# A change to a kernel

A Trainium2 kernel in raw Bass. Each change is traced through the code before it is run; then its result is given, and at the end why.

## The inputs

From the reference program:

~~~python
D_MODEL = 1024
BATCH = 1
SEQ = 512
DEPTH = 1
CHUNK = 64
N_BACK = 8
BAND = (N_BACK + 1) * CHUNK
N_HEADS = 8
HEAD_DIM = 64
ATTN_WIDTH = N_HEADS * HEAD_DIM
REL_CLIP = 256
SG_BLOCK = 128
SG_GROUPS = 4
SG_WIDTH = 512
SG_GROUP_DIM = SG_WIDTH // SG_GROUPS
IN_WIDTH = 3 * ATTN_WIDTH + 2 * SG_WIDTH + 2 * D_MODEL
N_EXPERTS = 32
TOP_K = 4
D_FF = D_MODEL
SWIGLU_LIMIT = 7.0
SWIGLU_ALPHA = 1.702
MOE_BLOCK = 128
EPS = 1e-6
kernel_name = "chunked_attn_gmlp_gated_moe_block"
_drawn_inputs = setup_inputs
def setup_inputs(seed: int = 0) -> dict:
    key = jax.random.key(seed)
    ks = jax.random.split(key, 24)
    f32 = jnp.float32
    def nrm(k, shape, scale):
        return jax.random.normal(k, shape, f32) * scale
    return {
        "x": nrm(ks[0], (BATCH, SEQ, D_MODEL), 1.0),
        "norm1_g": 1.0 + nrm(ks[1], (DEPTH, D_MODEL), 0.02),
        "w_in": nrm(ks[2], (DEPTH, D_MODEL, IN_WIDTH), D_MODEL ** -0.5),
        "q_norm_g": 1.0 + nrm(ks[3], (DEPTH, HEAD_DIM), 0.02),
        "k_norm_g": 1.0 + nrm(ks[4], (DEPTH, HEAD_DIM), 0.02),
        "rel_bias": nrm(ks[5], (DEPTH, N_HEADS, 2 * REL_CLIP + 1), 0.5),
        "sg_ln_g": 1.0 + nrm(ks[6], (DEPTH, SG_WIDTH), 0.02),
        "sg_ln_b": nrm(ks[7], (DEPTH, SG_WIDTH), 0.02),
        "sg_w": nrm(ks[8], (DEPTH, SG_GROUPS, SG_BLOCK, SG_BLOCK), SG_BLOCK ** -0.5),
        "sg_b": 1.0 + nrm(ks[9], (DEPTH, SG_GROUPS, SG_BLOCK), 0.02),
        "w_branch_a": nrm(ks[10], (DEPTH, ATTN_WIDTH, D_MODEL), ATTN_WIDTH ** -0.5),
        "w_branch_b": nrm(ks[11], (DEPTH, SG_WIDTH, D_MODEL), SG_WIDTH ** -0.5),
        "w_out": nrm(ks[12], (DEPTH, D_MODEL, D_MODEL), D_MODEL ** -0.5),
        "norm2_g": 1.0 + nrm(ks[13], (DEPTH, D_MODEL), 0.02),
        "router_w": nrm(ks[14], (DEPTH, D_MODEL, N_EXPERTS), D_MODEL ** -0.5),
        "router_b": nrm(ks[15], (DEPTH, N_EXPERTS), 0.01),
        "w_gate_up": nrm(ks[16], (DEPTH, N_EXPERTS, D_MODEL, 2 * D_FF), D_MODEL ** -0.5),
        "b_gate_up": nrm(ks[17], (DEPTH, N_EXPERTS, 2 * D_FF), 0.01),
        "w_down": nrm(ks[18], (DEPTH, N_EXPERTS, D_FF, D_MODEL), D_FF ** -0.5),
        "b_down": nrm(ks[19], (DEPTH, N_EXPERTS, D_MODEL), 0.01),
    }
def setup_inputs(seed=0):
    import zlib
    import numpy as np
    out = dict(_drawn_inputs(seed))
    spreads = {}
    factors = {'q_norm_g': 3.838,
     'k_norm_g': 4.602,
     'sg_ln_g': 2.678,
     'sg_ln_b': 8.988,
     'sg_b': 2.817,
     'b_gate_up': 8.0,
     'b_down': 8.0,
     'router_b': 3.766}
    for name, (base, spread) in spreads.items():
        noise = np.random.default_rng([zlib.crc32(name.encode()), seed]).standard_normal(out[name].shape)
        drawn = base * np.exp(spread * noise) if base else spread * noise
        out[name] = jnp.asarray(drawn.astype(out[name].dtype))
    for name, factor in factors.items():
        out[name] = (out[name] * factor).astype(out[name].dtype)
    return out
~~~

## The kernel

This version passes the check below. Parts that the changes do not touch are left out, as marked.

~~~python
from contextlib import ExitStack
import concourse.bass as bass
from concourse import mybir
ALU = mybir.AluOpType
ACT = mybir.ActivationFunctionType
AX_X = mybir.AxisListType.X
F32 = mybir.dt.float32
I32 = mybir.dt.int32
U32 = mybir.dt.uint32
P = 128
SLOTS = 12
CHUNK = 2048
REG = 2048
NEG = -1e30
def block_kernel(nc, x, norm1_g, w_in, q_norm_g, k_norm_g, rel_bias, sg_ln_g, sg_ln_b, sg_w, sg_b,
                 w_branch_a, w_branch_b, w_out, norm2_g, router_w, router_b,
                 w_gate_up, b_gate_up, w_down, b_down, out):
    _, S, D = x.shape
    H, REL = rel_bias.shape[1:]
    DH = q_norm_g.shape[1]
    G = sg_w.shape[1]
    SGW = sg_ln_g.shape[1]
    AW = H * DH
    E = router_w.shape[2]
    FF = w_down.shape[2]
    TOPK = 4
    CLIP = (REL - 1) // 2
    LIMIT, ALPHA, EPS = 7.0, 1.702, 1e-6
    T = S // P
# ... lines 30 to 36 stand in the diff
    UNITS = 8 + 4 + 8 + 8 + 4
    U_BASE, B_BASE, A_BASE, O_BASE = 8, 12, 20, 28
# ... lines 39 to 48 left out
    for kind, base, col in (("b", B_BASE, gb0), ("a", A_BASE, ga0)):
        for half in range(2):
# ... lines 51 to 73 left out
    h2_rows = nc.dram_tensor("h2_rows", (S, D), F32, kind="Internal").ap()
    rel_rows = nc.dram_tensor("rel_rows", (H, 5 * P), F32, kind="Internal").ap()
    gu_rows = w_gate_up.rearrange("l e k n -> (l e k) n")
    down_rows = w_down.rearrange("l e k n -> (l e k) n")
    out_rows = out.rearrange("b s d -> (b s) d")
    x_rows = x.rearrange("b s d -> (b s) d")
    with ExitStack() as ctx:
        def sb(name, shape, dt=F32):
            return ctx.enter_context(nc.sbuf_tensor(name, shape, dt))
        def sem(name):
            return ctx.enter_context(nc.semaphore(name))
        ring = sb("ring", [P, SLOTS, CHUNK])
        work = sb("work", [P, 13 * REG])
        def region(r, off, n):
            return work[:, r * REG + off:r * REG + off + n]
# ... lines 89 to 92 left out
        x2 = region(2, 0, 2 * REG).rearrange("p (t d) -> p t d", t=T)
# ... lines 94 to 98 left out
        relM = region(9, 0, 1024).rearrange("p (b n) -> p b n", b=2)
        srow = region(9, 1024, 1024).rearrange("p (b n) -> p b n", b=2)
# ... lines 101 to 107 stand in the diff
        ln_b = region(12, 512, 512)
# ... lines 109 to 118 left out
        TE = T * E
        logits, chosen, weight, hit, before, place_a = (
            rt[:, n * TE:(n + 1) * TE].rearrange("p (t e) -> p t e", t=T) for n in range(6))
# ... lines 122 to 134 left out
        col_code = rt[0:E, 1164:1165]
# ... lines 136 to 156 stand in the diff
        mean = sb("mean", [P, 8])
        smax = sb("smax", [P, 2])
        nmax = sb("nmax", [P, 2])
        ssum = sb("ssum", [P, 2])
        rsum = sb("rsum", [P, 2])
# ... lines 162 to 169 stand in the diff
        PJ = ctx.enter_context(nc.psum_tensor("PJ", [P, 2, 1024], F32))
        SBK = ctx.enter_context(nc.psum_tensor("SBK", [P, 2, 512], F32))
        TT = ctx.enter_context(nc.psum_tensor("TT", [P, 1024], F32))
        PT, PV = TT[:, 0:512], TT[:, 512:1024]
        YD = SBK[:, :, :].rearrange("p b n -> p (b n)")
        arrived = [sem(f"arrived{j}") for j in range(SLOTS)]
        x_in = [sem(f"x_in{t}") for t in range(T)]
        rows_in, bias_in, sgw_in, rel_in_s, ln_in = (sem(n) for n in
            ("rows_in", "bias_in", "sgw_in", "rel_in_s", "ln_in"))
        rel_stored, relM_in, x_again, late_in = (sem(n) for n in ("rel_stored", "relM_in", "x_again", "late_in"))
        pool_made = sem("pool_made")
# ... lines 181 to 183 left out
        bias_turned, bias_ready = sem("bias_turned"), sem("bias_ready")
# ... lines 185 to 199 left out
        x2_ready, x2_sq, x2_var, x2_std, h2_ready = (sem(n) for n in
            ("x2_ready", "x2_sq", "x2_var", "x2_std", "h2_ready"))
        h2_stored, out_stored = sem("h2_stored"), sem("out_stored")
        h2_turned, h2T_ready, logits_ready = sem("h2_turned"), sem("h2T_ready"), sem("logits_ready")
        top_ready, top_exp, chosen_ready, counted = (sem(n) for n in
            ("top_ready", "top_exp", "chosen_ready", "counted"))
        extra_cols, extra_base, extra_hot, extra_ready, routed = (sem(n) for n in
# ... lines 207 to 228 stand in the diff
            return eng.value_load(table[0:1, bass.ds(at, 1)], min_val=0, max_val=most)
        block = ctx.enter_context(nc.Block())
        @block.sync
        def _(sp):
            for t in range(T):
                sp.dma_start(xin[:, t, :], x_rows[t * P:(t + 1) * P, :]).then_inc(x_in[t], 16)
            for c, (kind, col, _) in enumerate(chunks):
                if c >= SLOTS:
                    sp.wait_ge(unit_ready, chunks[c - SLOTS][2])
                if kind == "in":
                    src, n = w_in[0, :, col:col + PAIRC], PAIRC
                elif kind == "o":
                    src, n = w_out[0, :, col:col + PAIRC], PAIRC
                else:
                    src, n = (w_branch_a if kind == "a" else w_branch_b)[0, :, col:col + 512], 512
                sp.dma_start(ring[:, slot(c), :].rearrange("p (k n) -> p k n", n=n),
# ... lines 245 to 251 stand in the diff
                if j < KD:
                    sp.dma_start(ring[:, j, :], gu_rows[bass.ds(e * D + j * P, P), :]).then_inc(arrived[j], 16)
# ... lines 254 to 257 left out
            for j in range(SLOTS):
                sp.wait_ge(unit_ready, chunks[DENSE - SLOTS + j][2])
                expert_chunk(0, j)
# ... lines 261 to 266 stand in the diff
                    used(i - 1, j)
                    expert_chunk(i, j)
            sp.wait_ge(routed, 1)
            n_extra = load(sp, NX_AT, EXTRA)
# ... lines 271 to 279 left out
        def _(pool):
            made = [0]
            def link(ins):
                made[0] += 1
                ins.then_inc(pool_made, 1)
                pool.wait_ge(pool_made, made[0])
# ... lines 286 to 298 left out
            nc.gpsimd.affine_select(out=sgw_rows, in_=sgw_rows, compare_op=ALU.is_ge, fill=0.0, base=0,
                                    pattern=[[0, G], [-1, P]], channel_multiplier=1).then_inc(sgw_masked, 1)
            pool.wait_ge(rel_stored, 16)
            pool.wait_ge(wT_ready, 1)
            for h in range(H):
                if h >= 2:
                    pool.wait_ge(smax_ready, T * (h - 1))
                src = bass.AP(rel_rows.tensor, h * 5 * P, [[1, P], [1, 4 * P]])
                pool.dma_start(relM[:, h % 2, :], src).then_inc(relM_in, 16)
# ... lines 308 to 348 stand in the diff
            with pool.Fori(1, E) as i:
                n, nn = load(pool, i + N_AT, S), load(pool, i + (N_AT + 1), S)
                gather(nn, i + 1)
                scatter(n, i)
# ... lines 353 to 374 stand in the diff
            def link(ins):
                made[0] += 1
                ins.then_inc(act_chain, 1)
                act.wait_ge(act_chain, made[0])
            act.dma_start(rows[0:KD, :], norm1_g.rearrange("l (k p) -> (l k) p", p=P)).then_inc(rows_in, 16)
            for r, g in ((KD, q_norm_g), (KD + 1, k_norm_g)):
                for half in range(2):
                    act.dma_start(rows[r:r + 1, half * DH:(half + 1) * DH], g[0:1, :]).then_inc(rows_in, 16)
            act.dma_start(sgw_rows, sg_w[0].rearrange("g t s -> t g s")).then_inc(sgw_in, 16)
# ... lines 384 to 391 stand in the diff
                if t:
# ... lines 393 to 396 left out
            link(nc.scalar.activation(rstd[:, 0:T], stat[:, 0:T], ACT.Sqrt, bias=eps[:, 0:1], scale=1.0 / D))
# ... lines 398 to 404 stand in the diff
            for u in range(4):
# ... lines 406 to 410 left out
                nc.scalar.activation(scratch, PJ[:, u % 2, :], ACT.Square).then_inc(qk_sq, 1)
# ... lines 412 to 477 left out
            nc.scalar.activation(rstd[:, 0:T], stat[:, 0:T], ACT.Sqrt, bias=eps[:, 0:1],
                                 scale=1.0 / D).then_inc(x2_std, 1)
            for t in range(T):
                act.wait_ge(h2_turned, t + 1)
                nc.scalar.activation(h2T[:, :, t * P:(t + 1) * P],
                                     PJ[:, t % 2, :].rearrange("p (k n) -> p k n", k=KD), ACT.Copy).then_inc(h2T_ready, 1)
            for t in range(T):
                act.wait_ge(top_ready, 1)
# ... lines 486 to 525 stand in the diff
        @block.vector
        def _(dve):
            made = [0]
            def link(ins):
                made[0] += 1
                ins.then_inc(dve_chain, 1)
                dve.wait_ge(dve_chain, made[0])
# ... lines 533 to 667 left out
                link(nc.vector.max_index(top_i[:, t, :], top[:, t, :], logits[:, t, :]))
# ... lines 669 to 675 stand in the diff
                if k == 0:
                    link(nc.vector.tensor_tensor(chosen, ie, idx, ALU.is_equal))
# ... lines 678 to 722 left out
            J = EXTRA + 1
            link(nc.vector.tensor_copy(table[0:1, XE_AT:XE_AT + J], SBK[0:1, 0, 16:16 + J]))
            link(nc.vector.tensor_copy(table[0:1, XB_AT:XB_AT + J], SBK[0:1, 0, 32:32 + J]))
# ... lines 726 to 806 stand in the diff
                    dve.nop()
        @block.tensor
        def _(pe):
            mm = nc.tensor.matmul
            def have(c):
                pe.wait_ge(arrived[slot(c)], 16 * uses(c))
            def wchunk(c, n):
                return ring[:, slot(c), :].rearrange("p (k n) -> p k n", n=n)
# ... lines 815 to 822 stand in the diff
            for g in range(G):
                last = nc.tensor.transpose(SBK[:, 1, g * P:(g + 1) * P], sgw_rows[:, g, :], ident[:])
            last.then_inc(sgw_turned, 1)
            for t in range(T):
# ... lines 827 to 829 left out
                for k in range(KD):
                    last = nc.tensor.transpose(PJ[:, t % 2, k * P:(k + 1) * P], xin[:, t, k * P:(k + 1) * P], ident[:])
# ... lines 832 to 979 left out
            J = EXTRA + 1
            for b in range(3):
                mm(SBK[0:1, 0, 16:16 + J], col_eb[:, 0:1], oh_x[:, b, :], start=(b == 0), stop=(b == 2))
            for b in range(3):
                for again in range(b + 1):
                    mm(SBK[0:1, 0, 32:32 + J], col_eb[:, 1:2], oh_x[:, b, :], start=(b == 0), stop=(b == 2 and again == b))
# ... lines 986 to 1076 stand in the diff
        'w_branch_a', 'w_branch_b', 'w_out', 'norm2_g', 'router_w', 'router_b',
        'w_gate_up', 'b_gate_up', 'w_down', 'b_down']
# ... lines 1079 to 1094 left out
~~~

## The check

Each version is built for the chip and then run in the instruction-level simulator with its race detector on. The run must end, and the outputs must be finite and agree with the reference within bounds. A version can fail by a data race, a semaphore race, a deadlock, NaN or inf, wrong values, a read of memory that it has not written, or a refusal by the build. The simulator fills memory that was never written with NaN and refuses most reads of bytes that still belong to an earlier tile.

## Change 1, to the kernel above

~~~diff
--- before.py
+++ after.py
@@ -30,7 +30,8 @@
     KD = D // P
     FT = FF // P
     HP = H // 2
-    SIZES = (64, 96, 128)
+    SIZES = {64: [(64, 0)], 96: [(64, 0), (32, 512)], 128: [(128, 0)]}
+    ROUNDS = {64: [(0, 0, 256), (0, 256, 256)], 96: [(0, 0, 512), (1, 0, 256)], 128: [(0, 0, 512), (0, 512, 512)]}
     EXTRA = S * TOPK // P - 1
     PAIRC = 256
     assert T == 4 and KD == 8 and FT == 8 and AW == 512 and SGW == 512 and DH == 64 and G == 4
@@ -101,7 +102,7 @@
         prow = region(10, 0, 1024).rearrange("p (b n) -> p b n", b=2)
         pcol = region(10, 1024, 1024).rearrange("p (b n) -> p b n", b=2)
         scratch = region(11, 0, 1024)
-        bias_rows = region(11, 1024, 768).rearrange("p (c n) -> p c n", c=6)
+        bias_rows = region(11, 1024, 512).rearrange("p (c n) -> p c n", c=4)
         gate = region(11, 0, 1024).rearrange("p (b n) -> p b n", b=2)
         gated = region(11, 1024, 512)
         ln_g = region(12, 0, 512)
@@ -136,21 +137,25 @@
         oh_x = rt[0:E, 1170:1170 + 3 * (EXTRA + 1)].rearrange("p (b j) -> p b j", b=3)
         xg = region(9, 0, 1024)
         yrow = region(9, 1024, 1024)
-        xT = region(10, 0, 1024).rearrange("p (k n) -> p k n", k=KD)
-        hh = region(10, 1024, 1024).rearrange("p (m n) -> p m n", m=FT)
-        eg = region(11, 0, 1024).rearrange("p (m n) -> p m n", m=FT)
-        eu = region(11, 1024, 1024).rearrange("p (m n) -> p m n", m=FT)
-        es = region(7, 0, 1024).rearrange("p (m n) -> p m n", m=FT)
-        iota_s = region(8, 0, 512)
-        onehot = region(8, 512, 512).rearrange("p (t n) -> p t n", t=T)
-        yT = region(8, 1024, 1024).rearrange("p (m n) -> p m n", m=KD)
+        xt = region(10, 0, 1024)
+        hh = region(10, 1024, 1024)
+        gs = region(11, 0, 1024)
+        us = region(11, 1024, 1024)
+        eg = region(7, 0, 1024)
+        eu = region(7, 1024, 1024)
+        es = region(6, 0, 1024)
+        slots_128 = region(8, 0, 512)
+        slots_64 = region(8, 512, P)
+        slots_32 = region(8, 640, P)
+        onehot = region(8, 1024, 1024).rearrange("p (b t n) -> p b t n", b=2, t=T)
+        wTe = region(6, 1024, 512)
+        bd_rows = region(1, 0, 1024)
         ident = sb("ident", [P, P])
         ones = sb("ones", [P, P])
         before_m = sb("before_m", [P, P])
         rows = sb("rows", [P, P])
         colT = sb("colT", [P, 10])
-        biasT = sb("biasT", [P, E * 2 * FT + E * KD])
-        bguT, bdT = biasT[:, 0:E * 2 * FT], biasT[:, E * 2 * FT:]
+        bguT = sb("bguT", [P, E * 2 * FT])
         eps = sb("eps", [P, 1])
         stat = sb("stat", [P, 16])
         rstd = sb("rstd", [P, 16])
@@ -162,8 +167,9 @@
         pos = sb("pos", [P, T, E + 1])
         vals = sb("vals", [P, T, E + 1, 2])
         val_e = sb("val_e", [P, T, 2])
-        plan_i = sb("plan_i", [P, 2], I32)
-        plan_w = sb("plan_w", [P, 2])
+        copy_no = sb("copy_no", [P, 2])
+        plan_i = sb("plan_i", [P, 4], I32)
+        plan_w = sb("plan_w", [P, 4])
         tokn = sb("tokn", [P, T])
         table = sb("table", [1, 80], I32)
         N_AT, XE_AT, XB_AT, NX_AT = 0, E + 1, E + 1 + EXTRA + 1, E + 1 + 2 * (EXTRA + 1)
@@ -207,22 +213,27 @@
             ("extra_cols", "extra_base", "extra_hot", "extra_ready", "routed"))
         hot_ready, plan_there, plan_ready = sem("hot_ready"), sem("plan_there"), sem("plan_ready")
         gathered, xg_turned, xT_ready = sem("gathered"), sem("xg_turned"), sem("xT_ready")
-        gu_ready, chunk_used, g_ready, s_ready, hh_ready = (sem(n) for n in
-            ("gu_ready", "chunk_used", "g_ready", "s_ready", "hh_ready"))
-        yd_ready, yT_ready, y_turned, y_ready, scattered = (sem(n) for n in
-            ("yd_ready", "yT_ready", "y_turned", "y_ready", "scattered"))
+        gu_ready, chunk_used, gs_ready, us_ready, turned, turned_read, g_ready, s_ready, hh_ready = (sem(n) for n in
+            ("gu_ready", "chunk_used", "gs_ready", "us_ready", "turned", "turned_read", "g_ready", "s_ready", "hh_ready"))
+        yd_ready, y_ready, scattered = (sem(n) for n in ("yd_ready", "y_ready", "scattered"))
+        weights_turned, wTe_ready, bd_in, bias_added, biased = (sem(n) for n in
+            ("weights_turned", "wTe_ready", "bd_in", "bias_added", "biased"))
         dve_chain, act_chain, pool_chain = sem("dve_chain"), sem("act_chain"), sem("pool_chain")
         def free_before(u):
             return u // 2
         def by_rows(eng, count, body):
-            with eng.If(count < SIZES[0] + 1):
-                body(SIZES[0])
+            with eng.If(count < 65):
+                body(64)
             with eng.Else():
-                with eng.If(count < SIZES[1] + 1):
-                    body(SIZES[1])
+                with eng.If(count < 97):
+                    body(96)
                 with eng.Else():
-                    body(SIZES[2])
+                    body(128)
                 eng.nop()
+        def turned_at(size, n_):
+            return (512 * n_, 512 * n_ + 256) if size == 64 else (0, 512)
+        def folded(rows_, b):
+            return rows_.rearrange("s (j n) -> (s j) n", j=P // b)
         def settle(eng):
             eng.wait_ge(routed, 1)
         def load(eng, at, most):
@@ -245,7 +256,7 @@
                              src.rearrange("(k p) n -> p k n", p=P)).then_inc(arrived[slot(c)], 16)
             def used(i, j):
                 if j in (KD - 1, SLOTS - 1):
-                    sp.wait_ge(gu_ready if j < KD else yd_ready, i * 2 + 2)
+                    sp.wait_ge(gu_ready if j < KD else yd_ready, i + 1)
                 else:
                     sp.wait_ge(chunk_used, i * (SLOTS - 2) + (j + 1 if j < KD else j))
             def expert_chunk(e, j):
@@ -261,6 +272,8 @@
             for t in range(T):
                 sp.wait_ge(h2_ready, t + 1)
                 sp.dma_start(h2_rows[t * P:(t + 1) * P, :], h2[:, t, :]).then_inc(h2_stored, 16)
+            for t in range(T):
+                sp.wait_ge(biased, t + 1)
                 sp.dma_start(out_rows[t * P:(t + 1) * P, :], x2[:, t, :]).then_inc(out_stored, 16)
             with sp.Fori(1, E) as i:
                 for j in range(SLOTS):
@@ -308,41 +321,61 @@
                 pool.wait_ge(relM_in, 16 * (h + 1))
                 nc.gpsimd.memset(relM[0:64, h % 2, 0:64], NEG).then_inc(relM_ready, 1)
             pool.wait_ge(unit_ready, A_BASE)
-            link(nc.gpsimd.iota(iota_s, pattern=[[1, S]], base=0, channel_multiplier=0,
-                                allow_small_or_imprecise_dtypes=True))
+            for table_, base, pattern in ((slots_128, 0, [[1, S]]), (slots_64, 0, [[0, 2], [1, 64]]),
+                                          (slots_32, 64, [[0, 4], [1, 32]])):
+                link(nc.gpsimd.iota(table_, pattern=pattern, base=base, channel_multiplier=0,
+                                    allow_small_or_imprecise_dtypes=True))
+            link(nc.gpsimd.memset(region(8, 1024, 1024), 0.0))
+            for j in range(4):
+                link(nc.gpsimd.memset(copy_no[32 * j:32 * j + 32, 0:1], float(j // 2)))
+                link(nc.gpsimd.memset(copy_no[32 * j:32 * j + 32, 1:2], float(j)))
             pool.dma_start(g2, norm2_g[0:1, :].to_broadcast([P, D])).then_inc(late_in, 16)
             pool.dma_start(rw, router_w[0].rearrange("(k p) e -> p k e", p=P)).then_inc(late_in, 16)
             pool.wait_ge(unit_ready, O_BASE)
             for t in range(T):
                 pool.dma_start(x2[:, t, :], x_rows[t * P:(t + 1) * P, :]).then_inc(x_again, 16)
-            link(nc.gpsimd.memset(xg, 0.0))
             pool.wait_ge(unit_ready, UNITS)
             link(nc.gpsimd.iota(iota_e, pattern=[[1, E]], base=0, channel_multiplier=0,
                                 allow_small_or_imprecise_dtypes=True))
             pool.dma_start(rb_all, router_b[0:1, :].to_broadcast([P, E])).then_inc(late_in, 16)
+            pool.dma_start(bd_rows[0:E, :], b_down[0]).then_inc(bd_in, 16)
             pool.wait_ge(h2_stored, 16 * T)
-            pool.wait_ge(out_stored, 16 * T)
             pool.wait_ge(routed, 1)
             def gather(n, item, first=False):
-                def go(rows_):
-                    nc.gpsimd.indirect_dma_start(
-                        out=xg[0:rows_, :], out_offset=None, in_=h2_rows[:, :],
-                        in_offset=bass.IndirectOffsetOnAxis(ap=plan_i[0:rows_, 0:1], axis=0)).then_inc(gathered, 16)
+                def go(size):
+                    blocks = SIZES[size]
+                    for n_, (b, off) in enumerate(blocks):
+                        nc.gpsimd.indirect_dma_start(
+                            out=xg[:, off:off + D * b // P], out_offset=None, in_=folded(h2_rows, b),
+                            in_offset=bass.IndirectOffsetOnAxis(ap=plan_i[:, n_:n_ + 1], axis=0)) \
+                            .then_inc(gathered, 32 // len(blocks))
                 pool.wait_ge(plan_ready, item + 1)
                 if not first:
                     pool.wait_ge(xg_turned, item)
                 settle(pool)
-                by_rows(pool, n, go)
+                if n is None:
+                    go(P)
+                else:
+                    by_rows(pool, n, go)
             def scatter(n, item, first=False):
-                def go(rows_):
-                    nc.gpsimd.indirect_dma_start(
-                        out=out_rows[:, :], out_offset=bass.IndirectOffsetOnAxis(ap=plan_i[0:rows_, 1:2], axis=0),
-                        in_=yrow[0:rows_, :], in_offset=None, compute_op=ALU.add).then_inc(scattered, 16)
+                def go(size):
+                    blocks = SIZES[size]
+                    for n_, (b, off) in enumerate(blocks):
+                        nc.gpsimd.indirect_dma_start(
+                            out=folded(out_rows, b),
+                            out_offset=bass.IndirectOffsetOnAxis(ap=plan_i[:, 2 + n_:3 + n_], axis=0),
+                            in_=yrow[:, off:off + D * b // P], in_offset=None, compute_op=ALU.add) \
+                            .then_inc(scattered, 32 // len(blocks))
                 pool.wait_ge(y_ready, item + 1)
-                if not first:
-                    pool.wait_ge(scattered, item * 16)
+                if first:
+                    pool.wait_ge(out_stored, 16 * T)
+                else:
+                    pool.wait_ge(scattered, item * 32)
                 settle(pool)
-                by_rows(pool, n, go)
+                if n is None:
+                    go(P)
+                else:
+                    by_rows(pool, n, go)
             gather(load(pool, N_AT, S), 0, first=True)
             gather(load(pool, N_AT + 1, S), 1)
             scatter(load(pool, N_AT, S), 0, first=True)
@@ -353,22 +386,12 @@
             n_extra = load(pool, NX_AT, EXTRA)
             with pool.Fori(0, EXTRA) as b:
                 with pool.If(b < n_extra):
-                    pool.wait_ge(plan_ready, b + (E + 2))
-                    pool.wait_ge(xg_turned, b + (E + 1))
-                    settle(pool)
-                    nc.gpsimd.indirect_dma_start(
-                        out=xg, out_offset=None, in_=h2_rows[:, :],
-                        in_offset=bass.IndirectOffsetOnAxis(ap=plan_i[:, 0:1], axis=0)).then_inc(gathered, 16)
-                    pool.wait_ge(y_ready, b + (E + 1))
-                    pool.wait_ge(scattered, b * 16 + E * 16)
-                    settle(pool)
-                    nc.gpsimd.indirect_dma_start(
-                        out=out_rows[:, :], out_offset=bass.IndirectOffsetOnAxis(ap=plan_i[:, 1:2], axis=0),
-                        in_=yrow, in_offset=None, compute_op=ALU.add).then_inc(scattered, 16)
+                    gather(None, b + (E + 1))
+                    scatter(None, b + E)
                 with pool.Else():
                     pool.nop()
-            pool.wait_ge(gathered, n_extra * 16 + (E + 1) * 16)
-            pool.wait_ge(scattered, n_extra * 16 + E * 16)
+            pool.wait_ge(gathered, n_extra * 32 + (E + 1) * 32)
+            pool.wait_ge(scattered, n_extra * 32 + E * 32)
         @block.scalar
         def _(act):
             made = [0]
@@ -384,8 +407,6 @@
             act.dma_start(rel_in[0:H, :], rel_bias[0]).then_inc(rel_in_s, 16)
             act.dma_start(bias_rows[:, 0:4, :], b_gate_up.rearrange("l e (m p) -> (l e m) p", p=P)
                           .rearrange("(c r) p -> r c p", r=P)).then_inc(bias_in, 16)
-            act.dma_start(bias_rows[:, 4:6, :], b_down.rearrange("l e (m p) -> (l e m) p", p=P)
-                          .rearrange("(c r) p -> r c p", r=P)).then_inc(bias_in, 16)
             act.wait_ge(cols_ready, 1)
             for t in range(T):
                 act.wait_ge(x_in[t], 16)
@@ -398,7 +419,7 @@
             act.wait_ge(rel_ready, 1)
             act.dma_start(rel_rows[:, :], rel_out[0:H, :]).then_inc(rel_stored, 16)
             act.wait_ge(bias_turned, 1)
-            nc.scalar.activation(biasT[:], TT[:, 0:768], ACT.Copy).then_inc(bias_ready, 1)
+            nc.scalar.activation(bguT[:], TT[:, 0:512], ACT.Copy).then_inc(bias_ready, 1)
             act.wait_ge(sgw_turned, 1)
             act.wait_ge(ln_in, 48)
             nc.scalar.activation(wT, SBK[:, 1, :].rearrange("p (g n) -> p g n", g=G), ACT.Copy).then_inc(wT_ready, 1)
@@ -486,40 +507,52 @@
                 nc.scalar.activation(prob[:, t, :], top[:, t, 0:TOPK], ACT.Exp, bias=neg_t[:, t:t + 1],
                                      accum_out=psum_t[:, t:t + 1]).then_inc(top_exp, 1)
             act.wait_ge(routed, 1)
+            def gate_rows(item):
+                def go(size):
+                    for n_, (blk, c0, w) in enumerate(ROUNDS[size]):
+                        o = SIZES[size][blk][1] + c0
+                        if n_ == 0:
+                            act.wait_ge(gu_ready, item + 1)
+                        nc.scalar.activation(gs[:, o:o + w], PJ[:, 0, o:o + w], ACT.Copy).then_inc(gs_ready, 1)
+                    for n_, (blk, c0, w) in enumerate(ROUNDS[size]):
+                        o = SIZES[size][blk][1] + c0
+                        act.wait_ge(g_ready, item * 2 + (n_ + 1))
+                        nc.scalar.activation(es[:, o:o + w], eg[:, o:o + w], ACT.Sigmoid, scale=ALPHA).then_inc(s_ready, 1)
+                return go
             def turned_in(item):
-                act.wait_ge(xg_turned, item + 1)
-                nc.scalar.activation(xT, TT[:, :].rearrange("p (k n) -> p k n", k=KD), ACT.Copy).then_inc(xT_ready, 1)
-            def sigmoids(item):
-                def go(n):
-                    for half in range(2):
-                        ms = slice(4 * half, 4 * half + 4)
-                        act.wait_ge(g_ready, item * 2 + (half + 1))
-                        nc.scalar.activation(es[:, ms, 0:n], eg[:, ms, 0:n], ACT.Sigmoid,
-                                             scale=ALPHA).then_inc(s_ready, 1)
+                def go(size):
+                    w = {64: 512, 96: 768, 128: 1024}[size]
+                    act.wait_ge(xg_turned, item + 1)
+                    nc.scalar.activation(xt[:, 0:w], TT[:, 0:w], ACT.Copy).then_inc(xT_ready, 1)
                 return go
             def results(item, first=False):
-                def go(n):
-                    act.wait_ge(y_turned, item + 1)
+                def go(size):
+                    act.wait_ge(yd_ready, item + 1)
                     if not first:
-                        act.wait_ge(scattered, item * 16)
-                    nc.scalar.activation(yrow[0:n, :], TT[0:n, :], ACT.Copy,
-                                         scale=plan_w[0:n, 1:2]).then_inc(y_ready, 1)
+                        act.wait_ge(scattered, item * 32)
+                    for n_, (b, off) in enumerate(SIZES[size]):
+                        w = D * b // P
+                        last = nc.scalar.activation(yrow[:, off:off + w], YD[:, off:off + w], ACT.Copy,
+                                                    scale=plan_w[:, 2 + n_:3 + n_])
+                    last.then_inc(y_ready, 1)
                 return go
-            turned_in(0)
-            n0 = load(act, N_AT, S)
-            by_rows(act, n0, sigmoids(0))
-            turned_in(1)
+            n0, n1 = load(act, N_AT, S), load(act, N_AT + 1, S)
+            by_rows(act, n0, turned_in(0))
+            act.wait_ge(weights_turned, 1)
+            nc.scalar.activation(wTe[0:E, :], PJ[0:E, 0, 0:512], ACT.Copy).then_inc(wTe_ready, 1)
+            by_rows(act, n0, gate_rows(0))
+            by_rows(act, n1, turned_in(1))
             by_rows(act, n0, results(0, first=True))
             with act.Fori(1, E) as i:
-                n = load(act, i + N_AT, S)
-                by_rows(act, n, sigmoids(i))
-                turned_in(i + 1)
+                n, nn = load(act, i + N_AT, S), load(act, i + (N_AT + 1), S)
+                by_rows(act, n, gate_rows(i))
+                by_rows(act, nn, turned_in(i + 1))
                 by_rows(act, n, results(i))
             n_extra = load(act, NX_AT, EXTRA)
             with act.Fori(0, EXTRA) as b:
                 with act.If(b < n_extra):
-                    turned_in(b + (E + 1))
-                    sigmoids(b + E)(P)
+                    turned_in(b + (E + 1))(P)
+                    gate_rows(b + E)(P)
                     results(b + E)(P)
                 with act.Else():
                     act.nop()
@@ -669,7 +702,7 @@
             link(nc.vector.tensor_scalar(neg_t, top[:, :, 0], -1.0, None, ALU.mult))
             nc.vector.tensor_copy(top_f, top_i).then_inc(top_ready, 1)
             dve.wait_ge(top_ready, 1)
-            dve.wait_ge(pool_made, 9 - 1)
+            dve.wait_ge(pool_made, 18)
             for k in range(TOPK):
                 idx = top_f[:, :, k:k + 1].to_broadcast(bc)
                 ie = iota_e.unsqueeze(1).to_broadcast(bc)
@@ -726,81 +759,102 @@
             nc.vector.tensor_copy(table[0:1, NX_AT:NX_AT + 1], SBK[0:1, 0, 48:49]).then_inc(routed, 1)
             dve.wait_ge(routed, 1)
             BASE = made[0]
-            def plan(e, slots, item, base, at):
-                for t in range(T):
-                    dve_i = nc.vector.tensor_scalar(onehot[:, t, :], slots, pos[:, t, bass.ds(e, 1)], None, ALU.is_equal)
-                    dve_i.then_inc(hot_ready, 1)
+            def plan(e, size, item, base, at, slots=None):
+                blocks = SIZES[size]
+                for n_, (b, _) in enumerate(blocks):
+                    of_block = slots if slots is not None else {128: slots_128[:, 0:P], 64: slots_64, 32: slots_32}[b]
+                    for t in range(T):
+                        nc.vector.tensor_scalar(onehot[:, n_, t, :], of_block, pos[:, t, bass.ds(e, 1)], None,
+                                                ALU.is_equal)
                 nc.vector.tensor_copy(val_e[:, :, :], vals[:, :, bass.ds(e, 1), :].rearrange("p t o c -> p t (o c)")) \
                     .then_inc(hot_ready, 1)
                 dve.wait_ge(plan_there, item + 1)
-                nc.vector.tensor_copy(plan_w[:, 0:1], YD[:, 1:2]).then_inc(dve_chain, 1)
+                nc.vector.tensor_copy(plan_w[:, 0:2], YD[:, 0:4].rearrange("p (b c) -> p b c", c=2)[:, :, 1]) \
+                    .then_inc(dve_chain, 1)
                 dve.wait_ge(dve_chain, base + at + 1)
-                nc.vector.tensor_copy(plan_i[:, 0:1], YD[:, 0:1]).then_inc(plan_ready, 1)
+                if size == P:
+                    last = nc.vector.tensor_copy(plan_i[:, 0:1], YD[:, 0:1])
+                else:
+                    for n_, (b, _) in enumerate(blocks):
+                        last = nc.vector.tensor_scalar(plan_i[:, n_:n_ + 1], YD[:, 2 * n_:2 * n_ + 1], float(P // b),
+                                                       copy_no[:, n_:n_ + 1], ALU.mult, ALU.add)
+                last.then_inc(plan_ready, 1)
+            by_rows(dve, load(dve, N_AT, S), lambda size: plan(0, size, 0, BASE, 0))
+            for t in range(T):
+                dve.wait_ge(bias_added, t + 1)
+                nc.vector.tensor_tensor(x2[:, t, :], x2[:, t, :], PJ[:, t % 2, :], ALU.add).then_inc(biased, 1)
             def take_plan(item, base, at, first=False):
                 dve.wait_ge(plan_ready, item + 1)
                 if not first:
-                    dve.wait_ge(scattered, item * 16)
-                nc.vector.tensor_copy(plan_w[:, 1:2], plan_w[:, 0:1]).then_inc(dve_chain, 1)
-                nc.vector.tensor_copy(plan_i[:, 1:2], plan_i[:, 0:1]).then_inc(dve_chain, 1)
+                    dve.wait_ge(scattered, item * 32)
+                nc.vector.tensor_copy(plan_w[:, 2:4], plan_w[:, 0:2]).then_inc(dve_chain, 1)
+                nc.vector.tensor_copy(plan_i[:, 2:4], plan_i[:, 0:2]).then_inc(dve_chain, 1)
                 dve.wait_ge(dve_chain, base + at + 2)
             def finish(e, item, base, at):
-                def go(n):
+                def go(size):
                     c = at
                     def link_(ins):
                         nonlocal c
                         c += 1
                         ins.then_inc(dve_chain, 1)
                         dve.wait_ge(dve_chain, base + c)
-                    for half in range(2):
-                        ms = slice(4 * half, 4 * half + 4)
-                        g_ps = PJ[:, 0, 512 * half:512 * half + 512].rearrange("p (m n) -> p m n", m=4)[:, :, 0:n]
-                        u_ps = PJ[:, 1, 512 * half:512 * half + 512].rearrange("p (m n) -> p m n", m=4)[:, :, 0:n]
-                        bg = bguT[:, bass.ds(e * (2 * FT) + 4 * half, 4)].unsqueeze(2).to_broadcast([P, 4, n])
-                        bu = bguT[:, bass.ds(e * (2 * FT) + (FT + 4 * half), 4)].unsqueeze(2).to_broadcast([P, 4, n])
-                        dve.wait_ge(gu_ready, item * 2 + (half + 1))
-                        link_(nc.vector.tensor_tensor(eg[:, ms, 0:n], g_ps, bg, ALU.add))
-                        nc.vector.tensor_scalar(eg[:, ms, 0:n], eg[:, ms, 0:n], LIMIT, None, ALU.min).then_inc(g_ready, 1)
-                        link_(nc.vector.tensor_tensor(eu[:, ms, 0:n], u_ps, bu, ALU.add))
-                        link_(nc.vector.tensor_scalar(eu[:, ms, 0:n], eu[:, ms, 0:n], LIMIT, -LIMIT, ALU.min, ALU.max))
-                        dve.wait_ge(g_ready, item * 2 + (half + 1))
-                        link_(nc.vector.scalar_tensor_tensor(eu[:, ms, 0:n], eu[:, ms, 0:n], 1.0, eg[:, ms, 0:n],
-                                                             ALU.add, ALU.mult))
-                        dve.wait_ge(s_ready, item * 2 + (half + 1))
-                        nc.vector.tensor_tensor(hh[:, ms, 0:n], eu[:, ms, 0:n], es[:, ms, 0:n], ALU.mult).then_inc(hh_ready, 1)
-                    for half in range(2):
-                        ms = slice(4 * half, 4 * half + 4)
-                        y_ps = YD[:, 512 * half:512 * half + 512].rearrange("p (m n) -> p m n", m=4)[:, :, 0:n]
-                        bd = bdT[:, bass.ds(e * KD + 4 * half, 4)].unsqueeze(2).to_broadcast([P, 4, n])
-                        dve.wait_ge(yd_ready, item * 2 + (half + 1))
-                        nc.vector.tensor_tensor(yT[:, ms, 0:n], y_ps, bd, ALU.add).then_inc(yT_ready, 1)
-                    assert c - at == 8
+                    for n_, (blk, c0, w) in enumerate(ROUNDS[size]):
+                        o = SIZES[size][blk][1] + c0
+                        if n_ == 0:
+                            dve.wait_ge(gu_ready, item + 1)
+                        nc.vector.tensor_copy(us[:, o:o + w], PJ[:, 1, o:o + w]).then_inc(us_ready, 1)
+                    for n_, (blk, c0, w) in enumerate(ROUNDS[size]):
+                        b, off = SIZES[size][blk]
+                        o, J = off + c0, P // b
+                        C = FT // J
+                        def tiles(ap):
+                            return ap.rearrange("p (c j n) -> p c j n", j=J, n=b)
+                        def bias(which):
+                            cols = bguT[:, bass.ds(e * (2 * FT) + which * FT, FT)].rearrange("p (j c) -> p c j", c=C)
+                            return cols[:, c0 // P:(c0 + w) // P, :].unsqueeze(3).to_broadcast([P, w // P, J, b])
+                        g_at, u_at = turned_at(size, n_)
+                        g, u, s, h = (a[:, o:o + w] for a in (eg, eu, es, hh))
+                        dve.wait_ge(turned, item * 2 + (n_ + 1))
+                        link_(nc.vector.tensor_tensor(tiles(g), tiles(TT[:, g_at:g_at + w]), bias(0), ALU.add))
+                        nc.vector.tensor_scalar(g, g, LIMIT, None, ALU.min).then_inc(g_ready, 1)
+                        nc.vector.tensor_tensor(tiles(u), tiles(TT[:, u_at:u_at + w]), bias(1),
+                                                ALU.add).then_inc(turned_read, 1)
+                        dve.wait_ge(turned_read, item * 2 + (n_ + 1))
+                        link_(nc.vector.tensor_scalar(u, u, LIMIT, -LIMIT, ALU.min, ALU.max))
+                        dve.wait_ge(g_ready, item * 2 + (n_ + 1))
+                        link_(nc.vector.scalar_tensor_tensor(u, u, 1.0, g, ALU.add, ALU.mult))
+                        dve.wait_ge(s_ready, item * 2 + (n_ + 1))
+                        nc.vector.tensor_tensor(h, u, s, ALU.mult).then_inc(hh_ready, 1)
+                    assert c - at == 6
                 return go
-            first_slots = iota_s[:, 0:P]
-            plan(0, first_slots, 0, BASE, 0)
-            take_plan(0, BASE, 1, first=True)
-            dve.wait_ge(gathered, 16)
-            plan(1, first_slots, 1, BASE, 3)
-            by_rows(dve, load(dve, N_AT, S), finish(0, 0, BASE, 4))
-            B1, STEP = BASE + 12, 11
+            n0 = load(dve, N_AT, S)
+            B0 = BASE + 1
+            take_plan(0, B0, 0, first=True)
+            dve.wait_ge(gathered, 32)
+            by_rows(dve, load(dve, N_AT + 1, S), lambda size: plan(1, size, 1, B0, 2))
+            by_rows(dve, n0, finish(0, 0, B0, 3))
+            STEP = 9
             with dve.Fori(1, E) as i:
-                base = i * STEP + (B1 - STEP)
+                base = i * STEP + B0
+                n, nn = load(dve, i + N_AT, S), load(dve, i + (N_AT + 1), S)
                 take_plan(i, base, 0)
-                dve.wait_ge(gathered, i * 16 + 16)
-                plan(i + 1, first_slots, i + 1, base, 2)
-                by_rows(dve, load(dve, i + N_AT, S), finish(i, i, base, 3))
-            B2 = B1 + (E - 1) * STEP
+                dve.wait_ge(gathered, i * 32 + 32)
+                settle(dve)
+                by_rows(dve, nn, lambda size: plan(i + 1, size, i + 1, base, 2))
+                by_rows(dve, n, finish(i, i, base, 3))
+            B2 = B0 + E * STEP
             n_extra = load(dve, NX_AT, EXTRA)
             with dve.Fori(0, EXTRA) as b:
                 with dve.If(b < n_extra):
                     e = load(dve, b + XE_AT, E - 1)
                     nb = load(dve, b + XB_AT, 3)
                     base = b * STEP + B2
-                    dve.wait_ge(scattered, b * 16 + E * 16)
-                    dve.wait_ge(gathered, b * 16 + (E + 1) * 16)
-                    plan(e, iota_s[:, bass.ds(nb * P, P)], b + (E + 1), base, 0)
+                    dve.wait_ge(scattered, b * 32 + E * 32)
+                    dve.wait_ge(gathered, b * 32 + (E + 1) * 32)
+                    plan(e, P, b + (E + 1), base, 0, slots=slots_128[:, bass.ds(nb * P, P)])
                     dve.wait_ge(plan_ready, b + (E + 2))
-                    nc.vector.tensor_copy(plan_w[:, 1:2], plan_w[:, 0:1]).then_inc(dve_chain, 1)
-                    nc.vector.tensor_copy(plan_i[:, 1:2], plan_i[:, 0:1]).then_inc(dve_chain, 1)
+                    nc.vector.tensor_copy(plan_w[:, 2:4], plan_w[:, 0:2]).then_inc(dve_chain, 1)
+                    nc.vector.tensor_copy(plan_i[:, 2:4], plan_i[:, 0:2]).then_inc(dve_chain, 1)
                     dve.wait_ge(dve_chain, base + 3)
                     finish(e, b + E, base, 3)(P)
                 with dve.Else():
@@ -815,8 +869,8 @@
             pe.wait_ge(pool_made, 5)
             pe.wait_ge(rows_in, 16 * 5)
             nc.tensor.transpose(SBK[:, 0, 0:KD + 2], rows[0:KD + 2, :], ident[0:KD + 2, 0:KD + 2]).then_inc(cols_turned, 1)
-            pe.wait_ge(bias_in, 32)
-            for c in range(6):
+            pe.wait_ge(bias_in, 16)
+            for c in range(4):
                 last = nc.tensor.transpose(TT[:, c * P:(c + 1) * P], bias_rows[:, c, :], ident[:])
             last.then_inc(bias_turned, 1)
             pe.wait_ge(sgw_masked, 1)
@@ -986,91 +1040,117 @@
             mm(SBK[0:1, 0, 48:49], col_eb[:, 1:2], col_nb, start=True, stop=True).then_inc(extra_ready, 1)
             pe.wait_ge(routed, 1)
             def plan(item):
-                pe.wait_ge(hot_ready, item * (T + 1) + (T + 1))
-                for t in range(T):
-                    last = mm(YD[:, 0:2], onehot[:, t, :], val_e[:, t, :], start=(t == 0), stop=(t == T - 1))
+                pe.wait_ge(hot_ready, item + 1)
+                for n_ in range(2):
+                    for t in range(T):
+                        last = mm(YD[:, 2 * n_:2 * n_ + 2], onehot[:, n_, t, :], val_e[:, t, :], start=(t == 0),
+                                  stop=(t == T - 1))
                 last.then_inc(plan_there, 1)
             def turn_in(item):
-                pe.wait_ge(gathered, item * 16 + 16)
-                for k in range(KD):
-                    last = nc.tensor.transpose(TT[:, k * P:(k + 1) * P], xg[:, k * P:(k + 1) * P], ident[:])
-                last.then_inc(xg_turned, 1)
+                def go(size):
+                    pe.wait_ge(gathered, item * 32 + 32)
+                    for b, off in SIZES[size]:
+                        for c in range(KD * b // P):
+                            at = slice(off + c * P, off + (c + 1) * P)
+                            last = nc.tensor.transpose(TT[:, at], xg[:, at], ident[:])
+                    last.then_inc(xg_turned, 1)
+                return go
             def arrived_in(j, item):
                 pe.wait_ge(arrived[j], item * 16 + 16 * (SLOT_USES[j] + 1))
-            def up(item, j, n):
+            def multiply(dst, lhs, b, off, tile, w, first, last_):
+                J = P // b
+                W, C = D // J, KD // J
+                j_in, c = divmod(tile, C)
+                for col in range(0, W, 512):
+                    for j in range(J):
+                        n = min(W, 512)
+                        ins = mm(dst[j * b:(j + 1) * b, off + col:off + col + n],
+                                 lhs[:, off + c * P + j_in * b:off + c * P + (j_in + 1) * b],
+                                 w[:, j * W + col:j * W + col + n], start=first, stop=last_)
+                return ins
+            def up(item, j, size):
                 arrived_in(j, item)
-                order = [(w, m) for half in range(2) for w in range(2) for m in range(4 * half, 4 * half + 4)]
-                for w, m in order:
-                    last = mm(PJ[:, w, m * P:m * P + n], ring[:, j, (w * FT + m) * P:(w * FT + m + 1) * P], xT[:, j, 0:n],
-                              start=(j == 0 and m % 4 == 0), stop=(j == KD - 1), skip_group_check=True)
-                    if j == KD - 1 and w == 1 and m == 3:
-                        last.then_inc(gu_ready, 1)
-                if j == KD - 1:
-                    last.then_inc(gu_ready, 1)
-                else:
-                    last.then_inc(chunk_used, 1)
+                for b, off in SIZES[size]:
+                    for w in range(2):
+                        last = multiply(PJ[:, w, :], xt, b, off, j, ring[:, j, w * FF:(w + 1) * FF], j == 0, j == KD - 1)
+                last.then_inc(gu_ready if j == KD - 1 else chunk_used, 1)
             def first_up(item):
-                def go(n):
+                def go(size):
                     pe.wait_ge(xT_ready, item + 1)
-                    up(item, 0, n)
+                    up(item, 0, size)
                 return go
             def rest_up(item):
-                def go(n):
+                def go(size):
                     for j in range(1, KD):
-                        up(item, j, n)
+                        up(item, j, size)
+                    for n_, (blk, c0, w) in enumerate(ROUNDS[size]):
+                        o = SIZES[size][blk][1] + c0
+                        pe.wait_ge(gs_ready, item * 2 + (n_ + 1))
+                        pe.wait_ge(us_ready, item * 2 + (n_ + 1))
+                        if n_ and size != 64:
+                            pe.wait_ge(turned_read, item * 2 + n_)
+                        for at, src in zip(turned_at(size, n_), (gs, us)):
+                            for c in range(0, w, P):
+                                to = at + c
+                                last = nc.tensor.transpose(TT[:, to:to + P], src[:, o + c:o + c + P], ident[:])
+                        last.then_inc(turned, 1)
                 return go
-            def down(item):
-                def go(n):
-                    for j in range(KD, SLOTS):
+            def down(item, js):
+                def go(size):
+                    for j in js:
                         arrived_in(j, item)
-                        if j % 2 == 0:
-                            pe.wait_ge(hh_ready, item * 2 + (1 + (j - KD) // 2))
-                        f = 2 * (j - KD)
-                        for m in range(KD):
+                        for n_, (b, off) in enumerate(SIZES[size]):
+                            if (n_, j) in {64: [(0, 8), (0, 9)], 96: [(0, 8), (1, 8)], 128: [(0, 8), (0, 10)]}[size]:
+                                second = (n_, j) != (0, 8)
+                                pe.wait_ge(hh_ready, item * 2 + (2 if second else 1))
                             for c in range(2):
-                                last = mm(YD[:, m * P:m * P + n],
-                                          ring[:, j, c * D + m * P:c * D + (m + 1) * P], hh[:, f + c, 0:n],
-                                          start=(f + c == 0 and m % 4 == 0), stop=(f + c == FT - 1),
-                                          skip_group_check=True)
-                            if j == SLOTS - 1 and m % 4 == 3:
-                                last.then_inc(yd_ready, 1)
-                        if j < SLOTS - 1:
-                            last.then_inc(chunk_used, 1)
-                    for m in range(KD):
-                        if m % 4 == 0:
-                            pe.wait_ge(yT_ready, item * 2 + (1 + m // 4))
-                            settle(pe)
-                        last = nc.tensor.transpose(TT[0:n, m * P:(m + 1) * P], yT[:, m, 0:n], ident[:])
-                    last.then_inc(y_turned, 1)
+                                f = 2 * (j - KD) + c
+                                last = multiply(YD, hh, b, off, f, ring[:, j, c * D:(c + 1) * D], f == 0, f == FT - 1)
+                        last.then_inc(yd_ready if j == SLOTS - 1 else chunk_used, 1)
                 return go
+            def item_tail(item, n, nn):
+                by_rows(pe, n, down(item, (8, 9)))
+                pe.wait_ge(turned_read, item * 2 + 2)
+                by_rows(pe, nn, turn_in(item + 1))
+                by_rows(pe, n, down(item, (10, 11)))
+            n0, n1 = load(pe, N_AT, S), load(pe, N_AT + 1, S)
             plan(0)
-            turn_in(0)
-            n0 = load(pe, N_AT, S)
+            for t in range(T):
+                last = nc.tensor.transpose(PJ[0:E, 0, t * P:(t + 1) * P], weight[:, t, :], ident[:])
+            last.then_inc(weights_turned, 1)
+            by_rows(pe, n0, turn_in(0))
+            pe.wait_ge(wTe_ready, 1)
+            pe.wait_ge(bd_in, 16)
+            for t in range(T):
+                if t >= 2:
+                    pe.wait_ge(biased, t - 1)
+                for c in range(2):
+                    last = mm(PJ[:, t % 2, c * 512:(c + 1) * 512], wTe[0:E, t * P:(t + 1) * P],
+                              bd_rows[0:E, c * 512:(c + 1) * 512], start=True, stop=True)
+                last.then_inc(bias_added, 1)
+            pe.wait_ge(biased, T)
             by_rows(pe, n0, first_up(0))
             plan(1)
             by_rows(pe, n0, rest_up(0))
-            turn_in(1)
-            pe.wait_ge(xT_ready, 2)
-            by_rows(pe, n0, down(0))
+            item_tail(0, n0, n1)
             with pe.Fori(1, E) as i:
-                n = load(pe, i + N_AT, S)
+                n, nn = load(pe, i + N_AT, S), load(pe, i + (N_AT + 1), S)
                 by_rows(pe, n, first_up(i))
+                pe.wait_ge(y_ready, i)
                 plan(i + 1)
                 by_rows(pe, n, rest_up(i))
-                pe.wait_ge(y_ready, i)
-                turn_in(i + 1)
-                pe.wait_ge(xT_ready, i + 2)
-                by_rows(pe, n, down(i))
+                item_tail(i, n, nn)
             n_extra = load(pe, NX_AT, EXTRA)
             with pe.Fori(0, EXTRA) as b:
                 with pe.If(b < n_extra):
+                    pe.wait_ge(y_ready, b + E)
                     plan(b + (E + 1))
-                    pe.wait_ge(y_ready, b + E)
-                    turn_in(b + (E + 1))
+                    turn_in(b + (E + 1))(P)
+                    first_up_b = b + E
                     pe.wait_ge(xT_ready, b + (E + 2))
-                    for j in range(KD):
-                        up(b + E, j, P)
-                    down(b + E)(P)
+                    up(first_up_b, 0, P)
+                    rest_up(first_up_b)(P)
+                    down(first_up_b, (8, 9, 10, 11))(P)
                 with pe.Else():
                     pe.nop()
 _INS = ['x', 'norm1_g', 'w_in', 'q_norm_g', 'k_norm_g', 'rel_bias', 'sg_ln_g', 'sg_ln_b', 'sg_w', 'sg_b',
~~~

### Trace

1. Hunks in order.
- Constants: `SIZES` becomes (rows, offset) blocks; `ROUNDS` is new.
- `bias_rows` shrinks to 4 chunks.
- Buffers: `xt`, `hh` region 10; `gs`, `us` region 11; `eg`, `eu` region 7; `es`, `wTe` region 6; `slots_*`, two-block `onehot` region 8; `bd_rows` region 1; `bguT` replaces `biasT`.
- `copy_no` new; `plan_i`, `plan_w` 4 columns.
- New semaphores; `by_rows` limits; `turned_at`, `folded`.
- SP: `used` waits `i + 1`; `out_rows` stores wait `biased`.
- Pool: three iotas, nine memsets, `xg` memset removed, `bd_rows` load, folded gather and scatter worth 32 per item, `out_stored` wait moved.
- ACT: `b_down` load removed, `bguT` copy, `gate_rows`, `turned_in`, `results` reading `YD`, `wTe` copy.
- DVE: `pool_made` 18, `plan`, bias add into `x2`, `take_plan`, `finish`, `STEP = 9`.
- PE: 4 bias transposes, `plan`, `turn_in`, `multiply`, `rest_up`, `down`, `item_tail`, bias matmuls, reordered loops.

2. `pool_made`. The old wait `9 - 1` = 8 covered early links, the `iota_s` link, the `xg` link and `iota_e`, so five early links, matching `pe.wait_ge(pool_made, 5)`. New count: 5 + 3 + 1 + 8 + 1 = 18, with `iota_e` last. The wait also orders `copy_no`, the slot tables and the `onehot` memset before DVE's `plan`.

3. Counts per item. Every `ROUNDS` entry has two rounds, so `gs_ready`, `us_ready`, `turned`, `turned_read`, `g_ready`, `s_ready`, `hh_ready` rise by 2; `gu_ready`, `yd_ready` by 1; `chunk_used` 7 + 3 = 10 = `SLOTS - 2`. `dve_chain`: 2 + 1 + 6 = 9; extras 1 + 2 + 6 = 9. `B0 = BASE + 1` absorbs `plan(0)`. `gathered` total: items 0 to E, (E + 1)·32. For sizes 64 and 128 one DMA increments 32; the Trainium skill, "DMA: Bandwidth & Descriptors", allows larger multiples of 16, with Pool adding the excess on this path. Only one item's gather is in flight, since `gather` waits `xg_turned >= item`, itself behind `gathered >= item * 32`.

4. Does the folded layout compute the right thing? Size 64, J = 2: partition p gets index token·2 + p//64, slot p % 64. After the transpose, `lhs[:, c*P + j_in*b ...]` holds features j_in·512 + c·128, and `divmod(tile, 4)` gives tile·128. Output half j lands on partitions j·64, columns 0:512. The bias view `(j c) -> p c j` picks tile j·C + c. For the 32-row block, c0 = 0, C = 2, offset 512, width 256 agree. The numbers hold.

5. `first_mm` in `multiply`. Size 96: block 0 uses bank 0 with partitions 0:64 and 64:128; block 1 uses bank 1, one quadrant per j. The Trainium skill, "PSUM — Partial Sum Buffer", says a start clears bits per bank and written quadrant, and groups in different quadrants are independent. PE's `plan` group 1 starts after group 0 stopped, and only bits clear. The j = 3 output starts at partition 96, a listed column position; whether the builder accepts this and the dropped `skip_group_check` is not in the printed lines.

6. `YD` bank 0, `plan` against `down`. `down(i)` starts on `YD` after `hh_ready`, which DVE raises after its `plan(i + 1)` reads. `plan(i + 1)` on PE waits `y_ready >= i`, so `results(i - 1)` has read `YD`. `plan(1)` follows `pe.wait_ge(biased, T)`, which DVE raises after the `plan(0)` reads. Closed. `YD[:, 0:4]` is written for every size, from the zeroed or earlier `onehot[:, 1]`.

7. `PJ` at the start. Transposes write `PJ[0:E, 0, 0:512]`; ACT copies after `weights_turned`; PE waits `wTe_ready` before the bias matmuls; t = 2, 3 wait `biased` 1, 2; `first_up(0)` follows `biased >= 4`. In the loop `first_up(i)` follows the `gs_ready`, `us_ready` waits at 2i in `rest_up(i - 1)`, so both copies have finished.

8. `TT` in `rest_up`, size 64. Round 0 writes 0:512 (bank 0), round 1 writes 512:1024 (bank 1), so DVE's reads of round 0 meet a different bank. Sizes 96 and 128 wait `turned_read >= 2i + 1`. ACT's `turned_in(i)` read came before `xT_ready`, awaited in `first_up(i)`. `item_tail` waits `turned_read >= 2i + 2` before `turn_in`. In the extras no such wait stands, but `y_ready >= b + E` implies `hh_ready` of the previous item, which follows both reads.

9. SBUF reuse. `gs`, `us`: rewritten after `gu_ready >= i + 1`, a matmul after the previous transposes. `xt`: `turned_in(i + 1)` waits `xg_turned`, after `up(i)`. `hh`: written after `turned`, after `down(i - 1)`. `eg`: behind `s_ready` of the previous item. `plan_w[:, 2:4]`: `take_plan(i)` waits `scattered >= 32i`, behind `y_ready >= i`. `plan_i[:, 1]` is unwritten until a size-96 plan, yet `take_plan` copies columns 0:2; it is int32 and only indexes a DMA for size 96, but it is a read of possibly unwritten bytes. The `xg` memset is gone, and `turn_in` reads exactly the columns gathered on all 128 partitions. Earlier users of regions 1, 6, 7, 8 are in lines left out.

10. Ordering inside DVE's `plan`. The `onehot` writes carry no increment; PE waits `hot_ready >= item + 1`, raised by the later `val_e` copy on the same FIFO queue. Likewise `plan_i[:, 0]` for size 96 and the first `yrow` block are covered only by the last instruction's increment on the same engine. The PSUM page gives these queues as strict FIFO with increments firing at completion; that a later completion covers an earlier one on DVE or ACT is not spelled out there. This stays a risk, not a shown fault.

11. Deadlock? Item 0: DVE `plan(0)` gets `plan_there` at once; `bias_added` needs `turn_in(0)`, hence `gathered`, which needs only `plan_ready` 1 and `h2_stored`, no longer `out_stored`. SP stores h2 before waiting `biased`. `scatter(0)` waits `out_stored` 64. Loop: `turn_in(i + 1)` needs `gather(i + 1)`, needing `plan_ready >= i + 2`, raised before `finish(i)`. `take_plan(i)` needs `scatter(i - 1)`, issued before `gather(i + 1)`. ACT's round-1 `gs` copy precedes its sigmoids, so PE's round 1 is fed. No cycle appears.

12. Scatter values. Padding slots get token 0, weight 0, and repeat indices within one accumulating DMA; the DMA page warns that one writer survives, which could lose token 0's addend. Whether `vals` steers empty slots elsewhere is in lines left out. For size 96 two accumulating DMAs overlap; real tokens are disjoint, but padding rows of block 1 can address the same `out_rows` bytes as block 0 if it holds token 0. Both write `out_rows` by data-dependent index with no wait between them, and the same page says accumulates beside one another on the same bytes lose writes. With count between 65 and 96, block 0 is full; token 0, when routed there, takes slot 0, and block 1's padding targets rows 0 to 3, the same bytes. Token 0 picks four experts and the mean count is 64, so this overlap is likely if padding indexes token 0.

13. Weighing. Counts, layouts and banks close. The leading exposure is the two unordered scatters of step 12 onto `out_rows`, with step 10 and the `plan_i[:, 1]` read behind it. The forecast is a data race.

Verdict before the run: it fails with a data race (chance of passing: 38 in 100).

### Result

The version passed the check.

## Why change 1 passed

A near version failed with a data race:

~~~text
PsumBankConflict: PSUM bank conflict (core 0): DVE READ(TT) and the earlier PE WRITE(TT) both use PSUM bank 6, partitions 0-31, and nothing orders them: the earlier instruction is PE instruction #1222 and engine DVE is only synchronized with PE instructions through #1220.
Prior Instruction I-4691 :  PE Matmult out=[dt.float32@TT_set+384:[[1024, 128], [1, 128]]] in=[dt.float32@ident_set:[[128, 128], [1, 128]], dt.float32@work_set+22912:[[26624, 128], [1, 128]]] start_tensor_calc=True stop_tensor_calc=True is_transpose=True tile_size=(128, 128) tile_position=(0, 0) 
[cut]
~~~

From that version to this one:

~~~diff
--- before.py
+++ after.py
@@ -231,4 +231,6 @@
                     body(128)
                 eng.nop()
+        def turned_at(size, n_):
+            return (512 * n_, 512 * n_ + 256) if size == 64 else (0, 512)
         def folded(rows_, b):
             return rows_.rearrange("s (j n) -> (s j) n", j=P // b)
@@ -811,9 +813,10 @@
                             cols = bguT[:, bass.ds(e * (2 * FT) + which * FT, FT)].rearrange("p (j c) -> p c j", c=C)
                             return cols[:, c0 // P:(c0 + w) // P, :].unsqueeze(3).to_broadcast([P, w // P, J, b])
+                        g_at, u_at = turned_at(size, n_)
                         g, u, s, h = (a[:, o:o + w] for a in (eg, eu, es, hh))
                         dve.wait_ge(turned, item * 2 + (n_ + 1))
-                        link_(nc.vector.tensor_tensor(tiles(g), tiles(TT[:, o % 512:o % 512 + w]), bias(0), ALU.add))
+                        link_(nc.vector.tensor_tensor(tiles(g), tiles(TT[:, g_at:g_at + w]), bias(0), ALU.add))
                         nc.vector.tensor_scalar(g, g, LIMIT, None, ALU.min).then_inc(g_ready, 1)
-                        nc.vector.tensor_tensor(tiles(u), tiles(TT[:, 512 + o % 512:512 + o % 512 + w]), bias(1),
+                        nc.vector.tensor_tensor(tiles(u), tiles(TT[:, u_at:u_at + w]), bias(1),
                                                 ALU.add).then_inc(turned_read, 1)
                         dve.wait_ge(turned_read, item * 2 + (n_ + 1))
@@ -1087,7 +1090,7 @@
                         if n_ and size != 64:
                             pe.wait_ge(turned_read, item * 2 + n_)
-                        for half, src in enumerate((gs, us)):
+                        for at, src in zip(turned_at(size, n_), (gs, us)):
                             for c in range(0, w, P):
-                                to = 512 * half + o % 512 + c
+                                to = at + c
                                 last = nc.tensor.transpose(TT[:, to:to + P], src[:, o + c:o + c + P], ident[:])
                         last.then_inc(turned, 1)
~~~

The tightest place is size 64 in `rest_up`, where PE skips the `turned_read` wait (`if n_ and size != 64`), so round 1's transposes can run while DVE reads round 0. The skill page on PSUM gives the rule: two engines on one bank and quadrant collide even on disjoint columns. `turned_at` keeps them apart. A row of `TT` holds 1024 fp32, two banks of 512. Round 0 uses 0:256 and 256:512, round 1 uses 512:768 and 768:1024.

The near version wrote to `512 * half + o % 512 + c`. Round 1 has o = 256, so its `gs` transposes went to columns 256 and 384, the bank of DVE's round-0 read of `TT[:, 0:256]`. The message names a PE transpose onto `TT_set+384` and a DVE read in bank 6, likely `TT`'s lower bank (4 banks for `PJ`, 2 for `SBK`). Its source offset agrees: 22912 = 11·2048 + 384, `gs` column 384. It is instruction #1222 while DVE is synchronized through #1220, which fits the second transpose after round 0's `turned` increment. The DVE instruction is cut from the message and is likely the gate add. Message and skill page agree. The skipped wait stands in both versions; only the bank split protects it here.

The trace in hindsight. Step 8 closed the real risk correctly. The forecast went wrong in step 12: "Padding slots get token 0, weight 0" was stated as fact, though the next sentence conceded that `vals` is filled in lines left out. A slot that no entry of `pos` matches does sum to 0 in `plan`, but the writers of `pos` and `vals` are not printed, so whether a slot stays unmatched, and hence the padding index, was unknown. Step 13 then ranked this conditional overlap, "likely if padding indexes token 0", as the leading fault while admitting that counts, layouts and banks close. The printed lines showed no certain fault, so the forecast should have been a pass.

Both unordered size-96 scatters do stand in the passing version and no race was reported; their effect on a chip is not run. Steps 9 and 10 raised the `plan_i[:, 0:2]` copy and the shared last increments; neither failed. Step 11 gives the Pool order correctly: `scatter(i - 1)` is issued before `gather(nn, i + 1)`, and its finding of no deadlock holds.

To carry over. Where a change drops a PE wait between two rounds that share a PSUM tensor, compute each round's columns divided by 512 and confirm that the writer's round and the reader's round fall in different banks. A suspected overlap that depends on index values produced in unprinted lines should not outrank checks that closed on printed ones.
